# A change to a kernel

A Trainium2 kernel in raw Bass. Each change is traced through the code before it is run; then its result is given, and at the end why.

## The inputs

From the reference program:

~~~python
D_MODEL = 2048
BATCH = 1
SEQ = 256
DEPTH = 1
S5_WIDTH = D_MODEL // 2
S5_GROUP = 16
S5_GROUPS = S5_WIDTH // S5_GROUP
S5_STATE = 64
S5_DT_MIN = 0.001
S5_DT_MAX = 0.1
DN_HEADS = 8
DN_DK = 128
DN_DV = 128
DN_QK_WIDTH = DN_HEADS * DN_DK
DN_V_WIDTH = DN_HEADS * DN_DV
DN_CONV = 4
DN_CHUNK = 64
DN_DT_MIN = 0.001
DN_DT_MAX = 0.1
FFN_DIM = 5632
FFN_CONV = 3
NORM_EPS = 1e-6
OFF_U = S5_WIDTH
OFF_QKV = OFF_U + 2 * DN_QK_WIDTH + DN_V_WIDTH
OFF_Z = OFF_QKV + DN_V_WIDTH
OFF_BETA = OFF_Z + DN_HEADS
OFF_ALPHA = OFF_BETA + DN_HEADS
OFF_GS = OFF_ALPHA + D_MODEL
N_IN = OFF_GS + D_MODEL
SPLITS = [OFF_U, OFF_QKV, OFF_Z, OFF_BETA, OFF_ALPHA, OFF_GS]
GRID_W = 64
CTX_LEN = 256
D_MIX = D_MODEL
D_ATTN = D_MIX // 2
D_RWKV = D_MIX - D_ATTN
HEAD_DIM = 64
N_HEADS_A = D_ATTN // HEAD_DIM
N_KV_HEADS = 4
GQA_GROUP = N_HEADS_A // N_KV_HEADS
WINDOW = 128
BLOCK = 128
BAND = BLOCK + 2 * WINDOW
ROPE_BASE = 10000.0
RWKV_HEAD = 64
N_HEADS_R = D_RWKV // RWKV_HEAD
def setup_inputs(seed=0):
    out = dict(first_inputs(seed))
    for name, value in second_inputs(seed + 1).items():
        if name != "x":
            out[name + "_2"] = value
    return out
def setup_inputs(seed=0):
    import zlib
    import numpy as np
    out = dict(_drawn_inputs(seed))
    spreads = {}
    factors = {'mix_norm_w': 4.271,
     's5_log_dt': 38.352,
     's5_a_re': 64.0,
     's5_a_im': 38.128,
     's5_b_re': 52.584,
     's5_b_im': 54.912,
     's5_c_re': 53.32,
     's5_c_im': 53.736,
     'dn_norm_w': 8.0,
     'ffn_norm_w': 3.855,
     'final_norm_w': 2.742,
     'ada_b_2': 2.781,
     'norm1_g_2': 5.249,
     'norm2_g_2': 26.113,
     'attn_sink_2': 8.0,
     'w_up_2': 13.557,
     'k_k_2': 200.0,
     'k_a_2': 5.173,
     'lnx_g_2': 172.43,
     'lnx_b_2': 200.0,
     'w0_2': 3.664}
    for name, (base, spread) in spreads.items():
        noise = np.random.default_rng([zlib.crc32(name.encode()), seed]).standard_normal(out[name].shape)
        drawn = base * np.exp(spread * noise) if base else spread * noise
        out[name] = jnp.asarray(drawn.astype(out[name].dtype))
    for name, factor in factors.items():
        out[name] = (out[name] * factor).astype(out[name].dtype)
    return out
~~~

## The kernel

This version passes the check below. Parts that the changes do not touch are left out, as marked.

~~~python
import concourse.bass as bass
from concourse import mybir
from contextlib import ExitStack
import numpy as np
F32 = mybir.dt.float32
F32R = mybir.dt.float32r
U32 = mybir.dt.uint32
ALU = mybir.AluOpType
ACT = mybir.ActivationFunctionType
AX = mybir.AxisListType
ds = bass.ds
P = 128
# ... lines 13 to 33 left out
    def did(self, name):
        assert self.names[self.k % len(self.names)] == name, (self.names[self.k % len(self.names)], name)
        self.k += 1
        return self.sem
    def at(self, i, name):
        return self.sem, i * len(self.names) + (self.names.index(name) + 1)
    def before(self, i, bodies=1):
# ... lines 41 to 55 left out
PARAMS = [("mix_norm", 16), ("ffn_norm", 16), ("final_norm", 16), ("a_re", 32), ("a_im", 32),
          ("log_dt", 32), ("s5_d", 8), ("conv", 96), ("dn_norm", 1), ("a_log", 1), ("dt_bias", 1),
          ("ffn_conv", 264), ("ada_b", 96), ("norm1", 16), ("norm2", 16), ("final2", 16),
          ("sink", 16), ("ts_prev", 28), ("ts_next", 28), ("w0", 16), ("a0", 16), ("k_k", 8),
# ... lines 60 to 65 left out
def program(nc, d):
    ctx = ExitStack()
    with ctx:
# ... lines 69 to 73 left out
        def steps(name, names):
            return Steps(sem(name), names.split())
# ... lines 76 to 158 left out
        po = [ctx.enter_context(nc.psum_tensor(f"po{n}", [P, 512], F32)) for n in range(4)]
        pa = [ctx.enter_context(nc.psum_tensor(f"pa{n}", [P, 512], F32)) for n in range(4)]
# ... lines 161 to 167 left out
        na = steps("na", "sq0 sq1 sq2 sq3 sqrt")
        nv = steps("nv", "var rec h0 h1 h2 h")
        np_ = steps("np_", "sum")
        sa = steps("split_act", "hi0 hi1 hi2 hi3")
        sv = steps("split_dve", "lo0 lo1 lo2 lo3")
# ... lines 173 to 196 left out
        def products(pe, rnd, k, tiles, bank, act_hi, act_lo, first, last, turn=None):
# ... lines 198 to 237 left out
        def norm_pe(pe, n):
# ... lines 239 to 242 left out
            mm.then_inc(np_.did("sum"), 1)
        def norm_dve(dve, n, w, out, x=x):
            dve.wait_ge(*np_.at(n, "sum"))
# ... lines 246 to 275 left out
        def freed(phase, i, per, o, r_off=0):
# ... lines 277 to 280 left out
        def settle(eng):
            eng.sem_inc(settled, 1)
# ... lines 283 to 290 left out
        cva = steps("cva", "silu")
# ... lines 292 to 294 left out
        s5ca = steps("s5_coef_act", "dt mag sin half")
        s5cv = steps("s5_coef_dve", "p1 p2 done")
        s5t = steps("s5_turns", "f0 f1 f2")
        s5g = steps("s5_trig", "sp sn hs sq cos")
        s5v = steps("s5_v", "c0 c1 c2 c3 v0 v1 v2 zr zi x0 x1 x2")
        s5_bu, s5_read, s5_sum, s5_gelu = sem("s5_bu"), sem("s5_read"), sem("s5_sum"), sem("s5_gelu")
        gate_done = sem("gate_done")
        una, unp = steps("unit_act", q_names([f"sq{p}" for p in range(8)] + ["sqrt"])), \
            steps("unit_pe", q_names([f"sum{p}" for p in range(8)] + [f"bc{p}" for p in range(8)]))
        unv = steps("unit_dve", q_names(["zero one hot s0 s1 eps rec"] + [f"mul{p}" for p in range(8)]))
        rwa = steps("rows_act", "beta exp ln ea egc kdec cols")
        rwv = steps("rows_dve", "neg g gc kdec")
        rwp = steps("rows_pe", "cols")
        dna = steps("dn_a", q_names(["e1 bv"] + [f"vn{c}" for c in range(NCH)] + ["sq o"]))
        dnv = steps("dn_v", q_names(["df kb el qg kg kd em at aqm aq init"]
                                    + [f"ur{c} st{c}" for c in range(NCH)] + ["var"]))
        dnp = steps("dn_p", q_names(["eg be gc kt kk kq vt"] + [f"ks{c} vn{c} o{c} st{c}" for c in range(NCH)] + ["sum"]))
        dn_wide = sem("dn_wide")
        dnta, dntv = steps("dn_tail_a", "sqrt"), steps("dn_tail_v", "rec o1 o2")
# ... lines 314 to 316 left out
        glu_v = steps("glu_v", "out")
        mrg_v, mrg_a, mrg_lo = steps("mrg_v", "sum"), sem("mrg_hi"), sem("mrg_lo")
# ... lines 319 to 628 left out
        def unit_act(act):
            for p in range(8):
                act.wait_ge(conv_read, 16)
                if p >= 2:
                    act.wait_ge(*unp.at(0, f"sum{p - 2}"))
# ... lines 634 to 641 left out
        def unit_pe(pe):
            yield
            for p in range(8):
# ... lines 645 to 652 left out
                mm.then_inc(unp.did(f"sum{p}"), 1)
# ... lines 654 to 669 left out
        def unit_dve(dve):
# ... lines 671 to 676 left out
            dve.tensor_reduce(n_s[S], ident[S, 0:8], AX.X, ALU.add).then_inc(unv.did("s0"), 1)
            dve.wait_ge(*unv.at(0, "s0"))
            dve.tensor_scalar(n_s[S], n_s[S], float(P) - 1.0, 1.0, ALU.mult, ALU.add).then_inc(unv.did("s1"), 1)
# ... lines 680 to 684 left out
            dve.wait_ge(*unv.at(0, "s1"))
# ... lines 686 to 819 left out
        def narrow(bank, first=0):
# ... lines 821 to 823 left out
        def blocks_pe(pe, n, sets, k, outs, lhs, rhs):
            settle(pe)
# ... lines 826 to 898 left out
        def dn_act(act, i):
# ... lines 900 to 905 left out
            act.wait_ge(*dnp.at(i, "vt"))
# ... lines 907 to 949 left out
        def dn_dve(dve, i):
# ... lines 951 to 981 left out
            dve.tensor_tensor(i_a[:], b4(0), i_a[:], ALU.mult).then_inc(dnv.did("at"), 1)
# ... lines 983 to 1005 left out
            dve.wait_ge(*dnp.at(i, "sum"))
            dve.tensor_scalar(d_nr[:], b2(0), 1.0 / P, EPS, ALU.mult, ALU.add).then_inc(dnv.did("var"), 1)
            yield
        def dn_pe(pe, i):
# ... lines 1010 to 1032 left out
            each(lambda a, t, m, s: pe.transpose(pa[3][:, m], v[:, a, s], ident[:]), "vt")
# ... lines 1034 to 1064 left out
            pe.matmul(pa[0][:], ones[:], d_qg[:], start=True, stop=True).then_inc(dnp.did("sum"), 1)
# ... lines 1066 to 1113 left out
                    if i == 0 and t == late:
                        pe.wait_ge(branch_lo, 2)
                    if late <= t < 24 + late:
                        next(glu)
                    what, b = DN_ADA.get(i * DN_TURNS + t, (None, 0))
                    if what == "chunk":
                        if b % 4 == 0:
                            pe.wait_ge(ada_read, b // 4)
                        ada_chunk(pe, b, po[3])
                    if what == "columns":
                        ada_columns(pe, b, ada_row_d, po[3])
        xc = sb("xc", [KD, T], A0 + 32)
        T2 = 2 * T
        zkv = sb("zkv", [16, T2], A0 + 32)
        zk, zv = zkv[:, 0:8, :], zkv[:, 8:16, :]
        zl = sb("zl", [2, T2], A0 + 64)
        kv = sb("kv", [4, T2], A0 + 68)
        zg = sb("zg", [2, T], A0 + 76)
        zr = sb("zr", [8, T], A0)
        q = sb("q", [8, T], A0 + 8)
        ts0 = sb("ts0", [28], A0 + 78)
        AT = A0 + 78.25
        t_cos = sb("t_cos", [T], AT)
        t_sin = sb("t_sin", [T], AT + 1)
        t_perm = sb("t_perm", [P], AT + 2)
        t_rot = sb("t_rot", [T], AT + 2.5)
        t_band = sb("t_band", [2, T2], AT + 3.5)
        t_dg = sb("t_dg", [4, P], AT + 7.5)
        t_st = [sb(f"t_st{e}", [4, 4], AT + 9.5 + e / 16) for e in range(2)]
        t_v = sb("t_v", [4, T], A0 + 16)
        t_s = [sb(f"t_s{e}", [4, T2], H0 + 8 * e) for e in range(2)]
        t_pt = sb("t_pt", [4, 4, P], H0 + 16)
        def pair(name, shape, offset, size):
            return [sb(f"{name}{e}", shape, offset + e * size) for e in range(2)]
        R2, R3, R4, RAW = A0 + 16, A0 + 68, A0 + 78.25, 32
        k_s, k_a, k_kd = pair("k_s", [T], H0, 1), pair("k_a", [T], H0 + 2, 1), pair("k_kd", [T], H0 + 4, 1)
        k_cs, k_gi, k_gp = pair("k_cs", [T], H0 + 6, 1), pair("k_gi", [T], H0 + 8, 1), pair("k_gp", [T], H0 + 10, 1)
        k_nt = pair("k_nt", [4, C], H0 + 8, 1)
        k_x, k_bo = k_s[0], k_a[0]
        k_bh, k_kh = pair("k_bh", [T], H0 + 12, 1), pair("k_kh", [T], H0 + 14, 1)
        j_a = {x: pair(f"j_a_{x}", [4, C], H0 + 16 + 2 * n, 1) for n, x in enumerate("cl")}
        j_inv = {x: pair(f"j_inv_{x}", [4, C], H0 + 20 + 2 * n, 1) for n, x in enumerate("cl")}
        j_p, j_work = pair("j_p", [4, C], 76, 1), pair("j_work", [4, C], 78, 1)
        k_ah, k_g = pair("k_ah", [4, T], H0 + 24, 4), pair("k_g", [4, T], R2, 4)
        k_vt = sb("k_vt", [8, P], R2 + 8)
        k_rh = pair("k_rh", [2, T], R2 + 12, 2)
        k_bk = pair("k_bk", [2, 8, P], RAW, 8)
        k_nv = pair("k_nv", [4, 2, P], 16, 4)
        k_ab, k_ak = pair("k_ab", [2, 4, C], 24, 2), pair("k_ak", [2, 4, C], 60, 2)
        k_masks = sb("k_masks", [11, C], R3)
        k_bd = sb("k_bd", [P], R3 + 2.75)
        k_w = sb("k_w", [4, P], R3 + 3.25)
        k_vs = sb("k_vs", [T], R3 + 5.25)
        k_st = pair("k_st", [P], R3 + 6.25, 0.5)
        k_rst, k_nrm, k_gt = (sb(n, [T], R4 + o) for o, n in enumerate(("k_rst", "k_nrm", "k_gt")))
        k_bv = sb("k_bv", [2, T], R4 + 3)
        k_y, k_ln = sb("k_y", [T], R4 + 5), sb("k_ln", [T], R4 + 6)
        k_kk = sb("k_kk", [T2], R4 + 7)
        k_u = [sb("k_u0", [P], R3 + 7.25), sb("k_u1", [P], R4 + 9)]
        k_S, k_ur = pair("k_S", [P], 84.5, 0.5), pair("k_ur", [P], 85.5, 0.5)
        o_hi = sb("o_hi", [KD, T], H0, F32R)
        o_lo = sb("o_lo", [KD, T], H0 + 16, F32R)
        def order(e):
            return range(NCH) if e == 0 else range(NCH - 1, -1, -1)
        xc_in = sem("xc_in")
        att_in, rwk_in = sem("att_in"), sem("rwk_in")
        k_up_in, k_gate_in = sem("k_up_in"), sem("k_gate_in")
        rop = steps("rope_pe", "rot")
        rov = steps("rope_dve", "sin cos add")
        vtp, vta = sem("att_v_pe"), sem("att_v_act")
        asp, asv = steps("att_s_pe", "s0 s1 s2 s3"), steps("att_s_dve", "s0 s1 s2 s3 m0 m1 m2 m3 c n d")
        aea, agv = steps("att_e_act", "p0 p1 p2 p3 e"), steps("att_g_dve", "den r g0 g1 g2 g3")
        atp, ata = steps("att_t_pe", "t0 t1 t2 t3 o"), steps("att_t_act", "t0 t1 t2 t3 o")
        low_a = sem("low_act")
        PERIOD = ("O C V C P O V C V O P C V C O V P C V C P V O C P V C P V C P V C P V C P").split()
        def by_chunk(first, per_chunk, x):
            out = []
            for s in range(NCH):
                for n in per_chunk(s, x == "l" and s == NCH - 1, x == "c" and s == 0):
                    out += [n.format(e=e, s=s) if "{e}" in n else n.format(s=s) for e in range(2)]
# ... lines 1194 to 1200 stand in the diff
                                                        for e in range(2))
                          + lat(x, "rh0 rh1 bo2 ") + "kq sq im0 im1 nt0 nt1 " + lat(x, "ab0 ab1 ak0 ak1 ") + "eps "
                          + lat(x, "bv ") + "rec kk") for x in "cl"}
        ch_p = {x: steps(f"ch_p_{x}", by_chunk([], lambda s, end, zero: ([] if zero else ["ks{e}_{s}"]) + ["u{e}_{s}"]
                         + ["d{e}_{s}"], x)) for x in "cl"}
        ch_a = {x: steps(f"ch_a_{x}", by_chunk([], lambda s, end, zero: ["u{e}_{s}"], x)) for x in "cl"}
        ch_v = {x: steps(f"ch_v_{x}", " ".join(
            ("" if x == "c" and s == 0 else f"ur0_{s} ur1_{s} ")
            + ("" if x == "l" and s == NCH - 1 else "sa0_0 sa1_0" if x == "c" and s == 0
               else f"sa0_{s} sa1_{s} sb0_{s} sb1_{s}") for s in range(NCH))) for x in "cl"}
        po_p, po_a, po_v = steps("po_p", "mean gate var"), steps("po_a", "y0 gt sq sqrt"), \
            steps("po_v", "y1 yc eps rec n1 n2 add out")
        k0a, k0v, k0p = steps("k0_act", "sqrt"), steps("k0_dve", "kq sq eps rec kk"), steps("k0_pe", "sum")
        X, I, inv_bank = (pa[2], po[2]), (pa[0], po[0], pa[1], po[1]), (pa[3], po[3])
        j_done = [(sem(f"jinv_pe{e}"), sem(f"jinv_dve{e}")) for e in range(2)]
        jinv = {x: [j_done[0] + ((j_a[x][0][:], j_work[0][:], j_inv[x][0][:], j_p[0][:]), (inv_bank[0], inv_bank[0]), "tt"),
                    j_done[1] + ((j_a[x][1][:], j_inv[x][1][:], j_work[1][:], j_p[1][:]), (inv_bank[1], inv_bank[1]), "t")] for x in "cl"}
        def mix_scales(dve, link, row, scale, g):
            link(dve.scalar_tensor_tensor(nscale[:, row, :], scale, 1.0, pcol(g, 0, KD), ALU.add, ALU.mult))
        def project2(pe):
            def piece(rnd, k, o, half, wide, turn):
                tiles = [(s, half * 8 + s) for s in range(8)]
                if not wide:
                    return products(pe, rnd, k, tiles, o % 4, h_hi, h_lo, half == 0, half == 1, turn)
                if turn is not None:
                    pe.wait_ge(free[o % 4], turn)
                pe.wait_ge(lo_ready, rnd * 8 + k + 1)
                for n, (s, t) in enumerate(tiles):
                    hi, lo = (w[:, k % 4, s * P:s * P + P] for w in (w_hi, w_lo))
                    for w, part in ((lo, 0), (hi, 1), (hi, 0)):
                        mm = pe.matmul(po[o % 4][:].rearrange("p (s t) -> p s t", s=2), w, hh[:, ::-1, part, t, :],
                                       start=half == 0 and n == 0 and w is lo,
                                       stop=half == 1 and n == 7 and w is hi and part == 0)
                return mm
            def part(rounds, r_off, wide):
                with pe.Fori(0, rounds) as i:
                    for k in range(8):
                        turn = i + (TURN0["w_in2"] + r_off) if k % 2 == 0 else None
                        piece(i + (ROUND0["w_in2"] + r_off), k, k // 2, k % 2, wide(k // 2), turn).then_inc(used, 1)
            part(5, 0, lambda o: True)
            part(1, 5, lambda o: o < 2)
            under = under_q_pe(pe)
            for r in range(6, 10):
                for k in range(8):
                    turn = r + TURN0["w_in2"] if k % 2 == 0 else None
                    piece(r + ROUND0["w_in2"], k, k // 2, k % 2, False, turn).then_inc(used, 1)
                    next(under)
        def shifted(dve, out, src, n, wide, at, inc):
            if wide:
                out, src = (v.rearrange("p (s t) -> p s t", s=2) for v in (out, src))
                a, b = (slice(None), slice(1, T)), (slice(None), slice(0, T - 1))
            else:
                a, b = (slice(1, T),), (slice(0, T - 1),)
            P0 = (slice(None),)
            dve.tensor_scalar(out, src, ts0[:, n], None, ALU.mult).then_inc(shift_sum, 1)
            dve.wait_ge(shift_sum, at + 1)
            dve.scalar_tensor_tensor(out[P0 + a], src[P0 + b], par[:, ds_of(COL["ts_prev"], n)], out[P0 + a],
                                     ALU.mult, ALU.add).then_inc(shift_sum, 1)
            dve.wait_ge(shift_sum, at + 2)
            dve.scalar_tensor_tensor(out[P0 + b], src[P0 + a], par[:, ds_of(COL["ts_next"], n)], out[P0 + b],
                                     ALU.mult, ALU.add).then_inc(inc, 1)
        shift_sum = sem("shift_sum")
        def ds_of(col, n):
            return ds(n.start + col, 1) if not isinstance(n, slice) else slice(col + n.start, col + n.start + 1)
        ROPE_AT = {0: 0, 2: 1, 9: 2, 11: 3, 13: 4, 15: 5, 18: 6, 21: 7, 24: 8, 27: 9}
        VT_AT = {4: 0, 6: 1}
        def rope_tile(n):
            return kv[:, n, T:T2] if n < 2 else q[:, n - 2, :]
        def under_q_pe(pe):
            for s in range(32):
                if s in ROPE_AT:
                    n = ROPE_AT[s]
                    pe.wait_ge(att_in, 64)
                    pe.wait_ge(*(freed("w_in2", 0, 4, n, 4) if n < 2 else freed("w_in2", (n - 2) // 4, 4, (n - 2) % 4, 6)))
                    pe.wait_ge(*rov.before(n))
                    pe.matmul(pa[0][:, 0:T], t_perm[:], rope_tile(n), start=True, stop=True).then_inc(rop.did("rot"), 1)
                if s in VT_AT:
                    j = VT_AT[s]
                    pe.wait_ge(*freed("w_in2", 0, 4, 2 + j, 4))
                    if j:
                        pe.wait_ge(vta, j)
# ... lines 1282 to 1340 left out
        def att_exp_act(act, b, heads):
            st = t_st[b % 2]
            for n in heads:
# ... lines 1344 to 1393 left out
        def ffn_up_act(act, phase, f, round_act):
            def body(i, rnd, k):
# ... lines 1396 to 1403 left out
                if k % 4 == 3:
                    act.wait_ge(ff_prod, j + (KF * f + 1))
                    settle(act)
# ... lines 1407 to 1465 left out
        def rk_pool(pool):
            def load(j, n, landed):
                pool.dma_start(k_w[:, n:n + 2], d["rk_w"][ds(j, 1), :, n:n + 2, :].rearrange("a p n c -> p (a n) c"))\
                    .then_inc(landed, 16)
            load(0, 0, k_up_in)
            load(0, 2, k_gate_in)
            pool.wait_ge(*pre_p["l"].at(0, "a1"))
            load(1, 0, k_up_in)
            with pool.Fori(1, 7) as j:
                pool.wait_ge(*pre_p["l"].at(j, "a1"))
                settle(pool)
                load(j + 1, 0, k_up_in)
                pool.wait_ge(*po_p.at(j - 1, "gate"))
                settle(pool)
                load(j, 2, k_gate_in)
            pool.wait_ge(*po_p.at(6, "gate"))
            load(7, 2, k_gate_in)
        def woven(**streams):
            for turn in PERIOD:
                stream = streams.get(turn)
                if stream is not None:
                    next(stream, None)
        def phases(eng, prep, inverse, chunk, post):
            def tile(j, q, behind=True):
                woven(C=chunk(eng, j, "c", q), V=inverse(eng, j, "l"), P=prep(eng, j + 1, "c", 1 - q),
                      O=post(eng, j - 1, 1 - q) if behind else None)
                woven(C=chunk(eng, j, "l", q), V=inverse(eng, j + 1, "c"), P=prep(eng, j + 1, "l", 1 - q))
            woven(P=prep(eng, 0, "c", 0))
            woven(V=inverse(eng, 0, "c"), P=prep(eng, 0, "l", 0))
            tile(0, 0, False)
            with eng.Fori(0, 3) as i:
                tile(i * 2 + 1, 1)
                tile(i * 2 + 2, 0)
            woven(C=chunk(eng, 7, "c", 1), V=inverse(eng, 7, "l"), O=post(eng, 6, 0))
            woven(C=chunk(eng, 7, "l", 1))
            woven(O=post(eng, 7, 1))
        def slot(x, q):
            return 2 * q + (x == "l")
        def inv_no(j, x):
            return j * 2 + (x == "l")
        def cols_of(x):
            return slice(off(x), off(x) + T)
        def two(bank, first=0):
            return bank[:, first:first + T].rearrange("p (n c) -> p n c", n=2)
        def first_unit(j, x):
            return isinstance(j, int) and j == 0 and x == "c"
        def prep_pe(pe, j, x, q):
            A, V, Q = pre_a[x], pre_v[x], pre_p[x]
            H, U = cols_of(x), slot(x, q)
            pe.wait_ge(k_up_in, j * 16 + 16)
            if x == "l":
                pe.wait_ge(*pre_v["c"].at(j, "kk"))
            elif not first_unit(j, x):
                pe.wait_ge(*pre_v["l"].at(j - 1, "kk"))
            settle(pe)
            for n, name in enumerate("sa"):
                for e in range(2):
                    pe.matmul(I[e][:, n * T:n * T + T], k_w[half(e), n, :], zl[half(e), n, H], start=True, stop=True)\
                      .then_inc(Q.did(f"{name}{e}"), 1)
            yield
            pe.wait_ge(*V.at(j, "vs"))
            behind = x == "c" and not (isinstance(j, int) and j < 2)
            if behind:
                pe.wait_ge(*po_a.at(j - 2, "gt"))
            for n in range(2):
                mm = pe.transpose(I[2][:, n * P:n * P + P], k_vs[:, n * P:n * P + P], ident[:])
            mm.then_inc(Q.did("vt"), 1)
            yield
            for e in range(2):
                pe.wait_ge(*V.at(j, f"kh{e}"))
                if e:
                    pe.wait_ge(*A.at(j, "vt"))
                elif behind:
                    pe.wait_ge(*po_v.at(j - 2, "eps"))
                for m, src in enumerate((k_bh, k_kh)):
                    for n in range(2):
                        o = (2 * m + n) * P
                        mm = pe.transpose(I[3 - e][:, o:o + P], src[e][:, n * P:n * P + P], ident[:])
                mm.then_inc(Q.did(f"bk{e}"), 1)
                yield
            def here(v, a, n, r):
                o = n * P + r * C
                if any(v is w for w in k_ah):
                    return v[half(a), U, o:o + C]
                return v[half(a), q, o:o + C] if any(v is w for w in k_rh) else v[half(a), o:o + C]
            def heads(swap, bank, w, m):
                settle(pe)
                for n in range(2):
                    for r in range(2):
                        mm = []
                        for e in range(2):
                            a = e ^ swap
                            o = (2 * a + n) * C
                            mm.append(pe.matmul(bank[e][half(r), o:o + C], here(w[e], a, n, r), here(m[e], a, n, r),
                                                start=True, stop=True))
# ... lines 1561 to 1581 stand in the diff
                        for e in range(2):
# ... lines 1583 to 1590 stand in the diff
                pe.wait_ge(*V.at(j, "rh1"))
                heads(0, I[0:2], k_bh, k_rh)[1].then_inc(Q.did("bh"), 1)
                pe.wait_ge(*Q.at(j, "bh"))
                for e, mm in enumerate(heads(1, I[0:2], k_bh, k_rh)):
                    mm.then_inc(Q.did(f"ab{e}"), 1)
            yield
            if x == "l":
                pe.wait_ge(*V.at(j, "ab1"))
                heads(0, I[0:2], k_kh, k_rh)[1].then_inc(Q.did("kh"), 1)
                pe.wait_ge(*Q.at(j, "kh"))
                for e, mm in enumerate(heads(1, I[0:2], k_kh, k_rh)):
                    mm.then_inc(Q.did(f"ak{e}"), 1)
            pe.wait_ge(*V.at(j, "sq"))
            pe.wait_ge(*A.at(j, "nv0"))
            pe.matmul(I[2][:, 0:T], k_bd[:], k_nrm[:], start=True, stop=True).then_inc(Q.did("sum"), 1)
            if x == "l":
                pe.wait_ge(*A.at(j, "nv1"))
                pe.matmul(I[3][:, 0:T], k_bd[:], k_bo[:], start=True, stop=True).then_inc(Q.did("bonus"), 1)
            yield
            yield
        def prep_act(act, j, x, q):
            A, V, Q = pre_a[x], pre_v[x], pre_p[x]
            U = slot(x, q)
            B = slice(2 * U, 2 * U + 2)
            for n, (out, col) in enumerate(((k_s, "w0"), (k_a, "a0"))):
                for e in range(2):
                    act.wait_ge(*Q.at(j, f"a{e}"))
                    settle(act)
                    act.activation(out[e][:], I[e][:, n * T:n * T + T], ACT.Sigmoid,
                                   bias=par[:, ds(j + (COL[col] + 8 * e), 1)]).then_inc(A.did(f"{'sa'[n]}{e}"), 1)
            yield
            act.wait_ge(*Q.at(j, "vt"))
            act.activation(k_vt[:, B], two(I[2]), ACT.Copy).then_inc(A.did("vt"), 1)
            for e in range(2):
                act.wait_ge(*V.at(j, f"sm{e}"))
                act.activation(k_gi[e][:], k_cs[e][:], ACT.Exp, scale=DECAY).then_inc(A.did(f"gi{e}"), 1)
                act.activation(k_gp[e][:], k_gp[e][:], ACT.Exp, scale=-DECAY).then_inc(A.did(f"gp{e}"), 1)
                act.activation(k_g[e][:, U], k_cs[e][:], ACT.Exp, scale=-DECAY).then_inc(A.did(f"g{e}"), 1)
                yield
                act.wait_ge(*Q.at(j, f"bk{e}"))
                act.activation(k_bk[e][:, :, B], I[3 - e][:].rearrange("p (m n c) -> p m n c", m=2, n=2), ACT.Copy)\
                   .then_inc(A.did(f"bk{e}"), 1)
            yield
            yield
            yield
            for e in range(2):
                act.wait_ge(*Q.at(j, f"nv{e}"))
                act.activation(k_nv[e][:, U], two(I[2 + e]), ACT.Copy).then_inc(A.did(f"nv{e}"), 1)
            yield
            act.wait_ge(*V.at(j, "eps"))
            act.activation(k_nrm[:], k_nrm[:], ACT.Sqrt).then_inc(A.did("sqrt"), 1)
            yield
        def prep_dve(dve, j, x, q):
            A, V, Q = pre_a[x], pre_v[x], pre_p[x]
            H, U = cols_of(x), slot(x, q)
            def then(ins, name):
                ins.then_inc(V.did(name), 1)
                dve.wait_ge(*V.at(j, name))
            def signal(ins, name):
                ins.then_inc(V.did(name), 1)
            def scale(name, e=0):
                return par[:, ds(j + (COL[name] + 8 * e), 1)]
            def tile(v, h=H):
                return v[:, ds(j, 1), h].rearrange("p a t -> p (a t)")
            zr_j = tile(zr, slice(0, T))
            signal(dve.tensor_copy(k_vs[:], tile(zv)), "vs")
            yield
            for e in range(2):
                dve.wait_ge(*A.at(j, f"s{e}"))
                s, b = (k_s[e][:], k_cs[e][:]) if e == 0 else (k_s[e][:, ::-1], k_cs[e][:, ::-1])
                then(dve.tensor_tensor_scan(b, k_rst[:], s, 0.0, ALU.mult, ALU.add), f"cs{e}")
                signal(dve.tensor_tensor(k_gp[e][:], k_cs[e][:], k_s[e][:], ALU.subtract), f"sm{e}")
                dve.wait_ge(*A.at(j, f"a{e}"))
                then(dve.tensor_scalar(k_kd[e][:], k_a[e][:], 1.0, scale("k_a"), ALU.subtract, ALU.mult), f"t{e}")
                then(dve.scalar_tensor_tensor(k_kd[e][:], k_kd[e][:], 1.0, tile(zk), ALU.add, ALU.mult), f"kd{e}")
                then(dve.tensor_tensor(k_bh[e][:], k_kk[:, H], k_a[e][:], ALU.mult), f"b0{e}")
                dve.wait_ge(*A.at(j, f"gi{e}"))
                signal(dve.tensor_tensor(k_bh[e][:], k_bh[e][:], k_gi[e][:], ALU.mult), f"b1{e}")
                signal(dve.tensor_tensor(k_kh[e][:], k_kd[e][:], k_gi[e][:], ALU.mult), f"kh{e}")
                dve.wait_ge(*A.at(j, f"gp{e}"))
                signal(dve.tensor_tensor(k_ah[e][:, U], k_kk[:, H], k_gp[e][:], ALU.mult), f"ah{e}")
                if x == "l":
                    bo = k_bo if e == 0 else k_x
                    signal(dve.scalar_tensor_tensor(bo[:], k_kd[e][:], scale("r_k"), zr_j, ALU.mult, ALU.mult), f"bo{e}")
                yield
            if x == "l":
                for e in range(2):
                    dve.wait_ge(*A.at(j, f"g{e}"))
                    signal(dve.tensor_tensor(k_rh[e][:, q], zr_j, k_g[e][:, U], ALU.mult), f"rh{e}")
                dve.wait_ge(*V.at(j, "bo1"))
                signal(dve.tensor_tensor(k_bo[:], k_bo[:], k_x[:], ALU.add), "bo2")
            if x == "c":
                other, raw_k, kk_col = cols_of("l"), tile(zk, cols_of("l")), scale("k_k")
# ... lines 1684 to 1692 left out
            for e in range(2):
                dve.wait_ge(*Q.at(j, f"im{e}"))
                signal(dve.tensor_tensor(j_a[x][e][:], narrow(I[e]), all4(6), ALU.mult), f"im{e}")
            for e in range(2):
                m = 6 + 2 * e
                dve.wait_ge(*Q.at(j, f"nt{e}"))
                signal(dve.tensor_tensor(k_nt[e][:], narrow(I[2 + e]), all4(m), ALU.mult), f"nt{e}")
            yield
            if x == "l":
                for e in range(2):
                    m = 7 + 2 * e
                    dve.wait_ge(*Q.at(j, f"ab{e}"))
                    signal(dve.tensor_tensor(k_ab[e][:, q], narrow(I[e]), all4(m), ALU.mult), f"ab{e}")
            yield
            if x == "l":
                for e in range(2):
                    m = 7 + 2 * e
                    dve.wait_ge(*Q.at(j, f"ak{e}"))
                    signal(dve.tensor_tensor(k_ak[e][:, q], narrow(I[e]), all4(m), ALU.mult), f"ak{e}")
            dve.wait_ge(*Q.at(j, "sum"))
            signal(dve.tensor_scalar(k_nrm[:], I[2][:, 0:T], 1e-12, None, ALU.max), "eps")
            if x == "l":
                dve.wait_ge(*Q.at(j, "bonus"))
                signal(dve.tensor_tensor(k_bv[:, q], I[3][:, 0:T], tile(zv), ALU.mult), "bv")
# ... lines 1717 to 1721 left out
        def inverse_pe(pe, j, x):
            yield
            pe.wait_ge(j_done[1][1], inv_no(j, x) * 17 + 3)
            settle(pe)
# ... lines 1726 to 1732 left out
        def inverse_dve(dve, j, x):
            dve.wait_ge(*pre_v[x].at(j, "im1"))
# ... lines 1735 to 1741 left out
        def chunk_pe(pe, j, x, q):
            A, V, Q = ch_a[x], ch_v[x], ch_p[x]
            U = slot(x, q)
            for s in range(NCH):
# ... lines 1746 to 1753 left out
                if not zero:
                    for e in range(2):
# ... lines 1756 to 1758 left out
                        pe.matmul(X[e][half(c % 2), 0:P], k_ah[e][:, U, c * C:c * C + C], k_S[e][:],
                                  start=True, stop=True).then_inc(Q.did(f"ks{e}_{s}"), 1)
                yield
                for e in range(2):
# ... lines 1763 to 1768 left out
                    settle(pe)
# ... lines 1770 to 1773 left out
                    mm.then_inc(Q.did(f"u{e}_{s}"), 1)
                yield
                for e in range(2):
# ... lines 1777 to 1783 left out
                    if x == "l":
                        o = slice(T + c * C, T + c * C + C)
                        pe.matmul(X[e][:, o], k_S[e][:], k_rh[e][:, q, c * C:c * C + C], start=True, stop=False)
# ... lines 1787 to 1791 left out
                    mm.then_inc(Q.did(f"d{e}_{s}"), 1)
# ... lines 1793 to 1802 left out
        def chunk_dve(dve, j, x, q):
            V, Q = ch_v[x], ch_p[x]
            U = slot(x, q)
            for s in range(NCH):
                zero, end = x == "c" and s == 0, x == "l" and s == NCH - 1
                if not zero:
                    for e in range(2):
                        c = order(e)[s]
                        r, n = half(c % 2), c // 2
                        dve.wait_ge(*Q.at(j, f"ks{e}_{s}"))
# ... lines 1813 to 1817 left out
                for e in range(2):
# ... lines 1819 to 1823 left out
                    dve.wait_ge(*Q.at(j, f"d{e}_{s}"))
# ... lines 1825 to 1837 left out
        def post_pe(pe, j, q):
            yield
            pe.wait_ge(*po_v.at(j, "y1"))
            settle(pe)
            pe.matmul(I[3][:, 0:T], k_bd[:], k_y[:], start=True, stop=True).then_inc(po_p.did("mean"), 1)
            pe.wait_ge(k_gate_in, j * 16 + 16)
            pe.matmul(I[2][:, 0:T], k_w[:, 2, :], zg[:, 0, :], start=True, stop=False)
            pe.matmul(I[2][:, 0:T], k_w[0:32, 3, :], zg[0:32, 1, :], start=False, stop=True)\
# ... lines 1846 to 1848 left out
            pe.matmul(I[3][:, 0:T], k_bd[:], k_ln[:], start=True, stop=True).then_inc(po_p.did("var"), 1)
            yield
        def post_act(act, j, q):
# ... lines 1852 to 1855 left out
            act.activation(k_gt[:], I[2][:, 0:T], ACT.Copy).then_inc(po_a.did("gt"), 1)
# ... lines 1857 to 1863 left out
        def post_dve(dve, j, q):
# ... lines 1865 to 1875 left out
            dve.scalar_tensor_tensor(k_y[:], I[3][:, 0:T], -1.0 / 64, k_y[:], ALU.mult, ALU.add).then_inc(po_v.did("yc"), 1)
            yield
            dve.wait_ge(*po_p.at(j, "var"))
            dve.tensor_scalar(k_ln[:], I[3][:, 0:T], 1.0 / 64, 64e-5, ALU.mult, ALU.add).then_inc(po_v.did("eps"), 1)
# ... lines 1880 to 1890 left out
        def first_keys_dve(dve):
# ... lines 1892 to 1894 left out
            dve.wait_ge(*k0p.at(0, "sum"))
# ... lines 1896 to 1932 left out
        def block2_act(act, round_act):
# ... lines 1934 to 1940 left out
            def on_kv(i, rnd, k):
                if k % 2:
                    act.wait_ge(used, rnd * 8 + k + 1)
                    settle(act)
# ... lines 1945 to 2061 left out
        def block2_pe(pe):
# ... lines 2063 to 2082 left out
            pe.matmul(pa[2][:, 0:T], k_bd[:], k_nrm[:], start=True, stop=True).then_inc(k0p.did("sum"), 1)
# ... lines 2084 to 2092 left out
        def chunk_rows(name, per=1):
# ... lines 2094 to 2165 left out
        def _(act):
# ... lines 2167 to 2194 left out
            def on_qkv(i, rnd, k):
                def silu(o):
                    act.wait_ge(*freed("w_in", i, 4, o, 2))
                    settle(act)
# ... lines 2199 to 2220 left out
            def on_merge(i, rnd, k):
                act.wait_ge(*mrg_v.at(i * 8 + k, "sum"))
                o = ds(i * 8 + k, 1)
                settle(act)
# ... lines 2225 to 2236 left out
        def _(dve):
# ... lines 2238 to 2301 left out
            def on_merge(i, rnd, k):
# ... lines 2303 to 2309 left out
                dve.tensor_tensor(g, g, sg[:, 1, :], ALU.add).then_inc(mrg_v.did("sum"), 1)
# ... lines 2311 to 2386 left out
    same = (t[:, None] // C) == (t[None, :] // C)
# ... lines 2388 to 2392 left out
    before = same & (t[:, None] < t[None, :])
# ... lines 2394 to 2404 left out
    two = np.arange(16)
# ... lines 2406 to 2427 left out
    one = lambda v: np.pad(np.asarray(v, f32)[:, None], ((0, P - len(v)), (0, 0)))
# ... lines 2429 to 2457 left out
def block2_layout(a, out, parts):
# ... lines 2459 to 2465 left out
    heads = [h for j in range(8) for h in ((j, 4 + j) if j < 4 else (4 + j, 8 + j))]
    q_cols = np.concatenate([np.arange(64) + 64 * h for h in heads])
# ... lines 2468 to 2486 left out
    parts.update({
        "ada_b": cols(g["ada_b"][0]), "norm1": cols(g["norm1_g"][0]), "norm2": cols(g["norm2_g"][0]),
        "final2": cols(g["final_norm_g"]), "sink": np.tile(g["attn_sink"][0][heads], (P, 1)),
        "ts_prev": ts(g["ts_prev"][0]), "ts_next": ts(g["ts_next"][0]),
        "w0": np.concatenate([cols(g["w0"][0, e]) for e in range(2)], 1),
        "a0": np.concatenate([cols(g["a0"][0, e]) for e in range(2)], 1),
# ... lines 2493 to 2497 left out
    same = (t[:, None] // C) == (t[None, :] // C)
# ... lines 2499 to 2525 left out
~~~

## The check

Each version is built for the chip and then run in the instruction-level simulator with its race detector on. The run must end, and the outputs must be finite and agree with the reference within bounds. A version can fail by a data race, a semaphore race, a deadlock, NaN or inf, wrong values, a read of memory that it has not written, or a refusal by the build. The simulator fills memory that was never written with NaN and refuses most reads of bytes that still belong to an earlier tile.

## Change 1, to the kernel above

~~~diff
--- before.py
+++ after.py
@@ -1194,7 +1194,7 @@
             return " ".join(first + out)
         def lat(x, names):
             return names if x == "l" else ""
-        pre_p = {x: steps(f"pre_p_{x}", "s0 s1 a0 a1 vt bk0 bk1 hd im0 im1 nt0 nt1 hv nv0 nv1 "
+        pre_p = {x: steps(f"pre_p_{x}", "s0 s1 a0 a1 vt bk0 bk1 hd0 hd1 im0 im1 nt0 nt1 nv0 nv1 "
                           + lat(x, "bh ab0 ab1 kh ak0 ak1 ") + "sum " + lat(x, "bonus")) for x in "cl"}
         pre_a = {x: steps(f"pre_a_{x}", "s0 s1 a0 a1 vt gi0 gp0 g0 bk0 gi1 gp1 g1 bk1 nv0 nv1 sqrt") for x in "cl"}
         pre_v = {x: steps(f"pre_v_{x}", "vs " + " ".join(f"cs{e} sm{e} t{e} kd{e} b0{e} b1{e} kh{e} ah{e} " + lat(x, f"bo{e} ")
@@ -1561,21 +1561,21 @@
                 return mm
             pe.wait_ge(*V.at(j, "ah1"))
             pe.wait_ge(*A.at(j, "a1"))
-            heads(0, I[0:2], (k_bh[0], k_ah[1]), (k_ah[0], k_bh[1]))
+            heads(0, I[0:2], (k_bh[0], k_ah[1]), (k_ah[0], k_bh[1]))[1].then_inc(Q.did("hd0"), 1)
             pe.wait_ge(*A.at(j, "bk1"))
-            heads(0, I[2:4], k_kh, k_ah)[1].then_inc(Q.did("hd"), 1)
-            yield
-            pe.wait_ge(*Q.at(j, "hd"))
+            heads(0, I[2:4], k_kh, k_ah)[1].then_inc(Q.did("hd1"), 1)
+            yield
+            pe.wait_ge(*Q.at(j, "hd0"))
             for e, mm in enumerate(heads(1, I[0:2], (k_bh[0], k_ah[1]), (k_ah[0], k_bh[1]))):
                 mm.then_inc(Q.did(f"im{e}"), 1)
+            pe.wait_ge(*Q.at(j, "hd1"))
             for e, mm in enumerate(heads(1, I[2:4], k_kh, k_ah)):
                 mm.then_inc(Q.did(f"nt{e}"), 1)
             yield
             pe.wait_ge(*V.at(j, "nt1"))
             for swap in range(2):
-                if swap:
-                    pe.wait_ge(*Q.at(j, "hv"))
-                settle(pe)
+                if not swap:
+                    settle(pe)
                 for a in range(2):
                     for n in range(2):
                         mm = []
@@ -1583,8 +1583,6 @@
                             r, o = half(e ^ swap), n * P + 64 * a
                             mm.append(pe.matmul(I[2 + e][r, o:o + 64], k_nt[e][r, 2 * a + n, :],
                                                 k_vt[r, 2 * U + n, half(a)], start=True, stop=True))
-                if swap == 0:
-                    mm[1].then_inc(Q.did("hv"), 1)
             for e in range(2):
                 mm[e].then_inc(Q.did(f"nv{e}"), 1)
             if x == "l":
~~~

### Trace

1. Hunks in order.
   - Hunk A: the `pre_p` list. `hd` becomes `hd0 hd1`, and `hv` goes.
   - Hunk B: the first `heads(0, I[0:2], ...)` now increments `hd0`, and the second, on `I[2:4]`, increments `hd1`.
   - Hunk C: the `im` heads wait for `hd0` only. A new wait for `hd1` stands before the `nt` heads.
   - Hunk D: in the `nv` loop the wait for `hv` goes, and `settle(pe)` runs for swap 0 only.
   - Hunk E: the `hv` increment goes.
   - Banks touched are `I = (pa[0], po[0], pa[1], po[1])`.

2. Step counts. Before, for "c": s0 s1 a0 a1 vt bk0 bk1 hd im0 im1 nt0 nt1 hv nv0 nv1 sum, 16 names. After: s0 s1 a0 a1 vt bk0 bk1 hd0 hd1 im0 im1 nt0 nt1 nv0 nv1 sum, also 16. For "l", six names (bh to ak1) and bonus are added, 23 both times. `did` asserts the program order. The code issues hd0, hd1, im0, im1, nt0, nt1, nv0, nv1, then bh for "l", which agrees with the list.

3. Semaphore values in "c". For j=0, hd0 is 8, hd1 is 9, im0 10, im1 11, nt0 12, nt1 13, nv0 14, nv1 15, sum 16. For j=3, hd0 is 56 and nv1 63. For j=7, hd0 is 120 and nv1 127. All waits take `at(j, name)`, so ACT and DVE move with the list. `rk_pool` waits for `a1`, still the fourth name. Does anything still ask for `hd` or `hv`? The printed `prep_act` and `prep_dve` ask for a, vt, bk, im, nt, nv, ab, ak, sum and bonus. Neither removed name occurs there.

4. Can the wait for hd0 deadlock? Its producer is the last matmul of the first `heads`, issued earlier on the same queue, and that matmul waits on nothing later. The wait at value 8 is followed by the im heads. The wait at 9 needs the hd1 matmul, which also lies before it. The `bk1` wait between the two producers is unchanged: it needs ACT's copy of the transposes, which PE issued earlier. No cycle appears.

5. Could a wrong increment meet the hd0 wait? Both hd0 and hd1 come from the e=1 matmul of a swap-0 heads, on row tile 64:128. The Trainium skill, on TensorE, says that matmuls start and complete in program order even when packed, and that one increment on the last-issued one is sound. Value 8 therefore means hd0.

6. What did hd protect? In `heads`, `a = e ^ swap` picks the row tile while `bank[e][half(r), ...]` receives both partition halves. Swap 0 writes bank e from row tile e, and swap 1 writes bank e from row tile 1-e. Both hit the same bank and the same quadrants, which the PSUM page measures as a collision when the two overlap.
   - For I[0:2], the swap-0 set is closed by `pe.wait_ge(*Q.at(j, "hd0"))` before im.
   - For I[2:4], the swap-0 set is closed by `pe.wait_ge(*Q.at(j, "hd1"))` before nt.
   - While im runs, the hd1 matmuls may still be in flight. They write pa[1] and po[1], while im writes pa[0] and po[0]. The banks are disjoint.

7. Does `[1]` on hd0 cover bank 0 too? Issue order in the last group is e=0, then e=1, and `mm[1]` completes last. The passing `hd` and `bh` rest on that same in-order completion, which step 5 supports.

8. Readers of im. DVE waits for `im{e}` and reads `narrow(I[e])`. That follows the wait for hd0, so both swaps have landed in I[e]. nt follows hd1 in the same way, and DVE reads I[2+e] after `nt{e}`. The old single hd gave no further cover to these readers.

9. Hunk D is the serious one. The matmul is `I[2 + e][r, o:o + 64]` with operands `k_nt[e][r, ...]` and `k_vt[r, ...]`, where `r = half(e ^ swap)`. By hand:
   - swap 0, e=0: pa[1], partitions 0-63, row tile 0-63.
   - swap 0, e=1: po[1], partitions 64-127, row tile 64-127.
   - swap 1, e=0: pa[1], partitions 64-127, row tile 64-127.
   - swap 1, e=1: po[1], partitions 0-63, row tile 0-63.
   Columns o are 0, 128, 64, 192 for (a,n) = (0,0), (0,1), (1,0), (1,1).

10. Is that a bank conflict without hv? The last swap-0 write to pa[1] (row tile 0) and the first swap-1 write to pa[1] (row tile 64) can overlap, as only one matmul lies between them and it uses the tile (64,64). They meet in one bank but in different quadrants: 0-1 against 2-3. The skill quotes AWS that different row tiles may not access one bank at the same time. It also gives each bank and partition as a separate RAM, says that disjoint column tiles may share a bank, and measures the TensorE pair failing for one bank × quadrant. This pair differs in column tile as well. The measured form does not cover it, while the vendor's blunt wording does. Risk remains if the detector goes by whole bank.

11. The has_written bits: each of these matmuls has `start=True, stop=True` and accumulates nothing. Swap 1 clears bits in quadrants that swap 0 did not write, and no later matmul adds onto these. Values stay right.

12. Does nv0 still cover swap 0's data for ACT? `two(I[2])` reads all 128 partitions after nv0. Swap 0's writes to pa[1] come earlier on PE and complete earlier, row tiles notwithstanding, by the ordering in step 5. The same holds for po[1] and nv1.

13. After the loop `mm` is swap 1's last pair, so nv0 and nv1 attach to the final e=0 and e=1 matmuls. The next PE writer of I[2], `sum`, waits for `nv0` on A, and `bonus` on I[3] waits for nv1. Neither changed.

14. The dropped second `settle(pe)` stood behind the dropped hv wait. It only increments `settled`. The operands in this loop use U and q as Python ints, and the first settle still follows the nt1 wait. Any count kept on `settled` is in left-out lines, but none is waited on in print.

15. Weighing: the counts, the order of `did` and both hd waits close. The riskiest new access is swap 1's write to pa[1] and po[1] beside swap 0's. It is closed by `r = half(e ^ swap)` standing in the output as well as in the operands, which keeps the quadrants disjoint. The change keeps the waits where quadrants coincide and drops the one where they do not. The forecast is a pass, with a PSUM bank conflict as the chief alternative.

Verdict before the run: it passes the check (chance of passing: 75 in 100).

### Result

The version passed the check. It also gave the right result on a Trainium2 chip.

## Why change 1 passed

A near version failed with a data race:

~~~text
PsumBankConflict: PSUM bank conflict (core 0): PE WRITE(pa0) and the earlier PE WRITE(pa0) both use PSUM bank 4, partitions 0-31, and nothing orders them: the earlier instruction is PE instruction #15128 and engine PE is only synchronized with PE instructions through #15123. PSUM collision: two Tensor Engine matmuls from different row tiles (stationary operands at SBUF partitions 0 and 64, tiling mode 64x64) write the same PSUM bank quadrant (partitions 0-63 and 0-63) without ordering. The PE array runs different row tiles of one tiling mode concurrently; on trn2 this is NRT error 1004 (PSUM_COLLISION) at 4 or more fp32 columns per matmul and silently wrong sums at 1-2 columns.
[cut]
~~~

From that version to this one (the hunks that bear on the fault; one other is left out):

~~~diff
--- before.py
+++ after.py
@@ -1195,6 +1195,6 @@
         def lat(x, names):
             return names if x == "l" else ""
-        pre_p = {x: steps(f"pre_p_{x}", "s0 s1 a0 a1 vt bk0 bk1 im0 im1 nt0 nt1 nv0 nv1 "
-                          + lat(x, "ab0 ab1 ak0 ak1 ") + "sum " + lat(x, "bonus")) for x in "cl"}
+        pre_p = {x: steps(f"pre_p_{x}", "s0 s1 a0 a1 vt bk0 bk1 hd0 hd1 im0 im1 nt0 nt1 nv0 nv1 "
+                          + lat(x, "bh ab0 ab1 kh ak0 ak1 ") + "sum " + lat(x, "bonus")) for x in "cl"}
         pre_a = {x: steps(f"pre_a_{x}", "s0 s1 a0 a1 vt gi0 gp0 g0 bk0 gi1 gp1 g1 bk1 nv0 nv1 sqrt") for x in "cl"}
         pre_v = {x: steps(f"pre_v_{x}", "vs " + " ".join(f"cs{e} sm{e} t{e} kd{e} b0{e} b1{e} kh{e} ah{e} " + lat(x, f"bo{e} ")
@@ -1563,11 +1562,12 @@
             pe.wait_ge(*V.at(j, "ah1"))
             pe.wait_ge(*A.at(j, "a1"))
-            heads(0, I[0:2], (k_bh[0], k_ah[1]), (k_ah[0], k_bh[1]))
+            heads(0, I[0:2], (k_bh[0], k_ah[1]), (k_ah[0], k_bh[1]))[1].then_inc(Q.did("hd0"), 1)
             pe.wait_ge(*A.at(j, "bk1"))
-            heads(0, I[2:4], k_kh, k_ah)
-            yield
-            settle(pe)
+            heads(0, I[2:4], k_kh, k_ah)[1].then_inc(Q.did("hd1"), 1)
+            yield
+            pe.wait_ge(*Q.at(j, "hd0"))
             for e, mm in enumerate(heads(1, I[0:2], (k_bh[0], k_ah[1]), (k_ah[0], k_bh[1]))):
                 mm.then_inc(Q.did(f"im{e}"), 1)
+            pe.wait_ge(*Q.at(j, "hd1"))
             for e, mm in enumerate(heads(1, I[2:4], k_kh, k_ah)):
                 mm.then_inc(Q.did(f"nt{e}"), 1)
@@ -1588,5 +1588,6 @@
             if x == "l":
                 pe.wait_ge(*V.at(j, "rh1"))
-                heads(0, I[0:2], k_bh, k_rh)
+                heads(0, I[0:2], k_bh, k_rh)[1].then_inc(Q.did("bh"), 1)
+                pe.wait_ge(*Q.at(j, "bh"))
                 for e, mm in enumerate(heads(1, I[0:2], k_bh, k_rh)):
                     mm.then_inc(Q.did(f"ab{e}"), 1)
@@ -1594,5 +1595,6 @@
             if x == "l":
                 pe.wait_ge(*V.at(j, "ab1"))
-                heads(0, I[0:2], k_kh, k_rh)
+                heads(0, I[0:2], k_kh, k_rh)[1].then_inc(Q.did("kh"), 1)
+                pe.wait_ge(*Q.at(j, "kh"))
                 for e, mm in enumerate(heads(1, I[0:2], k_kh, k_rh)):
                     mm.then_inc(Q.did(f"ak{e}"), 1)
~~~

The place that could most easily break is `heads`. Its output is `bank[e][half(r), o:o + C]` in both swaps, while the row tile follows `a = e ^ swap`. Swap 0 writes `pa[0]` from row tile 0 and swap 1 from row tile 64, into the same quadrants. `pe.wait_ge(*Q.at(j, "hd0"))` orders this for `I[0:2]`, and the wait for `hd1` for `I[2:4]`. The `im` set may overlap the `hd1` set, but their banks differ.

The near version had only `settle(pe)` before `im`, an increment and no wait, and had no `bh` or `kh` waits. Its message fits: two writes to `pa0`, stationary operands at partitions 0 and 64, outputs both on partitions 0-63, PE synchronized only through #15123 with the earlier write #15128. It does not say which set; `im`, `ab` and `ak` all make such a pair on `pa[0]`, each closed here by its wait.

The rule stands in the message and in the skill's PSUM page: different row tiles of one tiling mode must not write one bank × quadrant unordered.

Dropping `hv` is safe because the output there is `I[2 + e][r, o:o + 64]` with `r = half(e ^ swap)`: the swaps write `pa[1]` and `po[1]` on opposite partition halves.

The trace in hindsight. Step 6 decided the `heads` sets by finding the same quadrants and the wait that closes each bank pair; steps 9 and 10 decided the dropped `hv`. The counts recompute: 16 names for "c", 23 for "l", hd0 at 8, 56 and 120.

Step 10 left open AWS's wording that different row tiles may not access one bank at the same time. The simulator pass shows that its detector does not object to disjoint quadrants. The chip run gave the right result, which agrees with the skill's per-quadrant measurement but does not prove that the two writes ever overlapped.

Step 14 rested partly on left-out lines for any count kept on `settled`; the pass settles that for this version.

To carry over. When a wait between two sets of packed matmuls is removed or split, list for each bank the row tile and the output partitions of both sets: a wait or an explicit drain is needed where different row tiles of one tiling mode write the same bank and quadrant, and an increment such as `settle(pe)` does not supply it.
